# A change to a kernel

A Trainium2 kernel in raw Bass. Each change is traced through the code before it is run; then its result is given, and at the end why.

## The inputs

From the reference program:

~~~python
D_MODEL = 1024
BATCH = 1
SEQ = 256
DEPTH = 2
N_EVEN = (DEPTH + 1) // 2
N_ODD = DEPTH // 2
POOL_DIM = D_MODEL // 2
POOL_WINDOWS = (2, 4, 8, 16)
N_POOL_GROUPS = len(POOL_WINDOWS)
POOL_GROUP_DIM = POOL_DIM // N_POOL_GROUPS
MLA_HEADS = 8
QK_NOPE_DIM = 64
QK_ROPE_DIM = 32
QK_DIM = QK_NOPE_DIM + QK_ROPE_DIM
V_HEAD_DIM = 64
Q_LORA_RANK = 256
KV_LORA_RANK = 128
ROPE_BASE = 10000.0
Q_BLOCK = 128
EVEN_IN_DIM = POOL_DIM + Q_LORA_RANK + KV_LORA_RANK + QK_ROPE_DIM
EVEN_MIX_DIM = POOL_DIM + MLA_HEADS * V_HEAD_DIM
LRU_WIDTH = D_MODEL
LRU_HEADS = 4
LRU_HEAD_DIM = LRU_WIDTH // LRU_HEADS
CONV_WIDTH = 4
LRU_C = 8.0
MEM_TOKENS = 256
MEM_HEADS = 4
MEM_HEAD_DIM = D_MODEL // MEM_HEADS
D_FF = -(-8 * D_MODEL // (3 * 256)) * 256
RMS_EPS = 1e-6
NEG_INF = -1e30
CHUNK = 64
N_MIXERS = 2
N_HEADS = 16
HEAD_DIM = D_MODEL // N_HEADS
IDX_HEADS = 8
IDX_DIM = 64
TOPK_MAX = 256
ROPE_THETA = 10000.0
SSM_GROUP = 16
N_GROUPS = D_MODEL // SSM_GROUP
SSM_STATE = 64
def setup_inputs(seed=0):
    out = dict(first_inputs(seed))
    for name, value in second_inputs(seed + 1).items():
        if name != "x":
            out[name + "_2"] = value
    return out
def setup_inputs(seed=0):
    import zlib
    import numpy as np
    out = dict(_drawn_inputs(seed))
    spreads = {}
    factors = {'ev_norm': 3.595,
     'ev_pool_scale': 3.606,
     'ev_q_norm': 8.0,
     'ev_kv_norm': 7.825,
     'od_norm': 5.236,
     'od_b_rgate': 8.0,
     'od_b_igate': 8.0,
     'xa_norm_x': 8.0,
     'xa_norm_mem': 8.0,
     'ffn_norm': 2.735,
     'norm_mix_2': 5.742,
     'norm_ffn_2': 6.466,
     'attn_q_gain_2': 8.0,
     'attn_k_gain_2': 8.0,
     'ssm_a_re_2': 64.0,
     'ssm_a_im_2': 37.552,
     'ssm_log_dt_2': 45.096,
     'ssm_b_re_2': 48.36,
     'ssm_b_im_2': 49.944,
     'ssm_c_re_2': 49.672,
     'ssm_c_im_2': 54.312,
     'ffn_conv_b_2': 6.893}
    for name, (base, spread) in spreads.items():
        noise = np.random.default_rng([zlib.crc32(name.encode()), seed]).standard_normal(out[name].shape)
        drawn = base * np.exp(spread * noise) if base else spread * noise
        out[name] = __import__('jax').numpy.asarray(drawn.astype(out[name].dtype))
    for name, factor in factors.items():
        out[name] = (out[name] * factor).astype(out[name].dtype)
    return out
~~~

## The kernel

This version passes the check below. Parts that the changes do not touch are left out, as marked.

~~~python
from contextlib import ExitStack
import concourse.bass as bass
import numpy as np
from concourse import mybir
F32 = mybir.dt.float32
I32 = mybir.dt.int32
ALU = mybir.AluOpType
ACT = mybir.ActivationFunctionType
AX = mybir.AxisListType
P = 128
S = 256
D = 1024
KD = D // P
FF = 2816
KF = FF // P
MLA_H, NOPE, ROPE, VH = 8, 64, 32, 64
MEM_H, MEM_D = 4, 256
DSA_H, DSA_D, IDX_H = 16, 64, 8
STATE_TILES = 32
TOPK = 64
RING = 4
SLOT = 1024
EPS = 1e-6
NEG = -1e30
PICKED = -3e38
ROUND = 12582912.0
LOG2E = 1.4426950408889634
LN2_HI, LN2_LO = 0.693359375, -2.12194440e-4
TWO_PI = [6.28125, float(np.float32(2 * np.pi - 6.28125) // 2.0**-21 * 2.0**-21)]
TWO_PI.append(2 * np.pi - TWO_PI[0] - TWO_PI[1])
STAGES = [
    ("ev_in", 8, 8), ("xk0", 8, 8), ("q_up", 2, 8), ("xv0", 4, 2), ("kv_up", 1, 6), ("pool", 1, 4), ("xv0b", 4, 2),
    ("att0", 0, 4),
    ("ev_out", 8, 8), ("xq0", 8, 8), ("att1", 0, 8), ("xo0", 8, 8),
    ("up0", 44, 44), ("down0", 24, 8),
    ("od_xb", 8, 8), ("gates", 4, 16), ("od_gate", 8, 8), ("od_out", 8, 8),
    ("xq1", 8, 8), ("ada_rows0", 0, 1), ("xk1", 8, 8), ("xv1", 4, 2), ("xv1b", 4, 2), ("ada_cols0", 0, 1), ("att2", 0, 8),
    ("xo1", 8, 8),
    ("up1", 44, 44), ("ada_rows1", 0, 1), ("down1", 24, 8), ("ada_cols1", 0, 1),
    ("dki", 1, 1), ("dqi", 4, 4), ("dwi", 0, 1), ("dk", 8, 8), ("dq", 8, 8), ("dv", 4, 2), ("dvb", 4, 2), ("att3", 0, 8),
    ("do", 8, 8),
    ("up2", 44, 44), ("down2", 24, 8),
    ("s5", 0, 8), ("glu", 16, 16),
    ("up3", 44, 44), ("down3", 24, 8),
]
SLOT0, TILE0 = {}, {}
_s = _t = 0
for _name, _n, _m in STAGES:
    SLOT0[_name], TILE0[_name] = _s, _t
    _s, _t = _s + _n, _t + _m
NSLOTS = -(-_s // RING) * RING
COUNT = {name: (n, m) for name, n, m in STAGES}
ADA_TWICE = (3, 5, 8, 12, 15, 18)
ADA_UP0 = (0, 1, 1) + tuple(k for k in range(2, 21) if k not in (9, 17))
ADA_SLOTS = [
    ("ev_out", range(8)), ("xq0", (1, 2, 3, 4, 5, 6, 7, 7)), ("xo0", range(8)),
    ("up0", [2 * k + e for e, k in zip((0, 0, 1) + (0,) * 17, ADA_UP0)]),
    ("od_xb", (0, 1)),
    ("xq1", (0, 1)), ("xk1", range(8)), ("xv1", range(8)), ("xo1", range(0, 8, 2)),
    ("up1", [2 * k + e for k in range(22) for e in range(2 if k in ADA_TWICE else 1)]),
]
ADA_AFTER = [SLOT0[_name] + i for _name, _at in ADA_SLOTS for i in _at]
N_ADA = len(ADA_AFTER)
assert N_ADA == 96 and ADA_AFTER == sorted(ADA_AFTER)
N_WIDE = 44
ADA_HOME = [a % (4 if a < N_WIDE else 2) for a in range(N_ADA)]
ADA_TURN = [ADA_HOME[:a].count(ADA_HOME[a]) + 1 for a in range(N_ADA)]
ADA_FREE = [max((b + 1 for b in range(a) if ADA_HOME[b] == ADA_HOME[a]), default=0) for a in range(N_ADA)]
FAST = [(f"down{i}", 4, 3) for i in range(4)]
CHUNK0, FAST_SLOT = {}, {}
_chunks = 0
for _name, _m, _c in FAST:
    CHUNK0[_name] = _chunks
# ... lines 74 to 86 stand in the diff
PARTS0, _n = {}, 0
for _name in ("q_up", "kv_up", "pool", "gates"):
    PARTS0[_name] = _n
    _n += COUNT[_name][1]
COLS = [
    ("ev_norm", 8), ("pool_scale", 4), ("q_norm", 2), ("kv_norm", 1), ("od_norm", 8), ("conv_w", 32),
    ("conv_b", 8), ("b_r", 8), ("b_i", 8), ("lam", 8), ("xa_x", 16), ("xa_mem", 16), ("ffn_norm", 16),
    ("final_norm", 8), ("c", 8), ("ada_b", 96), ("norm_mix", 16), ("norm_ffn", 16), ("q_gain", 1),
    ("k_gain", 1), ("d_skip", 8), ("fconv_w", 2 * 3 * 44), ("fconv_b", 88), ("w_i", 64),
    ("a_re", 32), ("a_im", 32), ("log_dt", 32),
    ("ident", 128), ("headsum", 128), ("turn", 128), ("tri", 384), ("chunk", 384), ("freq", 2), ("sign", 1),
    ("pool_inv", 64), ("time", 256), ("pick", 63), ("wi_sum", 8),
]
COL0, _n = {}, 0
for _name, _m in COLS:
    COL0[_name] = _n
    _n += _m
NCOLS = _n
FIRST_COLS = 16
CHUNK = 4
CHUNKS = S // CHUNK
S5_ORDER = list(reversed(range(KD)))
EV_ORDER = (7, 5, 3, 1, 6, 4, 2, 0)
HEADS = (MLA_H, MEM_H, MEM_H, DSA_H)
class Attention:
    def __init__(self, n, causal, scale, heads_per_tile, tiles_per_head):
        self.n, self.causal, self.scale = n, causal, scale
        self.heads, self.unit0 = HEADS[n], sum(HEADS[:n])
        self.tile0 = TILE0[f"att{n}"]
        self.heads_per_tile, self.tiles_per_head = heads_per_tile, tiles_per_head
        self.keys = (P, S) if causal else (S, S)
        self.first = (0, self.keys[0])
        self.width = sum(self.keys)
        self.turned_at = {(0, 0): 0, (0, 1): P, (1, 1): S} if causal else \
            {(c, b): c * S + b * P for c in range(2) for b in range(2)}
    def tiles(self, h):
        return [self.tile0 + self.tiles_per_head * h + i for i in range(self.tiles_per_head)]
ATT = [
    Attention(0, True, (NOPE + ROPE) ** -0.5, 2, 1),
    Attention(1, False, MEM_D**-0.5, 1, 2),
    Attention(2, False, MEM_D**-0.5, 1, 2),
    Attention(3, True, DSA_D**-0.5, 2, 1),
]
class Link:
    def __init__(self, eng, sem):
        self.eng, self.sem, self.n = eng, sem, 0
    def __call__(self, ins):
        self.n += 1
        ins.then_inc(self.sem, 1)
        self.eng.wait_ge(self.sem, self.n)
def at(buf, k, n=1, lo=0, hi=P):
    if isinstance(k, int):
        return buf[lo:hi, k * S:(k + n) * S]
    return buf[lo:hi, bass.ds(k * S, n * S)]
def build_program(nc, stream, ada_in, ssm_in, cols_in, x_in, mem_in, pos_in, out):
    with ExitStack() as ctx:
        def sb(name, width, dt=F32):
            return ctx.enter_context(nc.sbuf_tensor(name, [P, width], dt))
        def sem(name):
            return ctx.enter_context(nc.semaphore(name))
        ring = [sb(f"ring{i}", SLOT) for i in range(RING)]
        cols = sb("cols", NCOLS)
        ones = sb("ones", P)
        X = sb("X", KD * S)
# ... lines 151 to 214 left out
        acc_free = sem("acc_free")
# ... lines 216 to 318 left out
        def mid_sum_homes(i, c):
            first = probs if c == 0 else (M, chunk_tab, None, M)[i] if c == 1 else None
            if first is not None:
# ... lines 322 to 338 left out
        def sum_uses(name, n, e):
            return 4 * (CHUNK0[name] + n) + sum_order(n).index(e) + 1
# ... lines 341 to 348 left out
        def _(sp):
# ... lines 350 to 381 left out
            for n, k in enumerate(DOWN_ORDER):
# ... lines 383 to 386 left out
        def _(pe):
# ... lines 388 to 397 left out
            def bank_free(tile):
                pe.wait_ge(acc_free, tile + 1)
            def product(dst, w, src, cols_per=P, first=True, last=True, fresh=None, order=None):
                order = order or range(len(src) - 1, -1, -1)
                for n, (k, r) in enumerate((k, src[k]) for k in order):
                    if fresh is not None and n % 2 == 0:
# ... lines 404 to 407 left out
            def first_tile(name, src, arrived, base):
                w = slot_in(name, 0)
                bank_free(TILE0[name])
# ... lines 411 to 415 left out
            def linear(name, src, fresh=None, first=0, between=None, order=None):
                n = COUNT[name][0]
                for k in range(first, n):
                    w = slot_in(name, k)
                    bank_free(TILE0[name] + k)
                    b = acc[(TILE0[name] + k) % 4]
                    product(b[:, 0:S], w, [at(src, i) for i in range(KD)], fresh=fresh if k == first else None,
                            order=order if k > first else None).then_inc(slot_used, 1)
# ... lines 424 to 440 left out
            def lead(tiles, src, width=S, last=KD - 1, whole=False, second=None):
                before = outs[0]
                outs[0] += 4
                for j, (name, tile) in enumerate(tiles):
                    w = slot_in(name, tile)
                    t = TILE0[name] + tile
                    bank_free(t)
# ... lines 448 to 457 left out
            def late_lead(tiles, src, width=S, whole=False, second=None):
                before = outs[0]
                outs[0] += 4
                for js, rows in ((range(2), DOWN_ORDER[0:6]), (range(2), DOWN_ORDER[6:8]), (range(2, len(tiles)), DOWN_ORDER)):
                    for j in js:
# ... lines 463 to 465 left out
                        bank_free(t)
                        for k in rows:
# ... lines 468 to 470 left out
                            mm = nc.tensor.matmul(acc[t % 4][:, 0:width], w[:, k * P:(k + 1) * P], src(k, width),
                                                  start=k == 0, stop=k == DOWN_ORDER[-1])
                        if rows[-1] == DOWN_ORDER[-1]:
                            mm.then_inc(slot_used, 1)
                        elif j == 1:
                            sums(DOWN_ORDER[-1], whole, second)
                return before
            def value_rows(name, src, n):
                t, k = TILE0[name], n % 8
                if k == 0:
                    bank_free(t + 1)
# ... lines 482 to 517 left out
            def down(name):
                i = int(name[-1])
                for j in range(4):
                    t = TILE0[name] + 2 * j
                    bank_free(t + 1)
# ... lines 523 to 533 left out
                            pe.wait_ge(s5_local, 8)
                        block_product(a[:, 0:P], w[:, 0:h * P], x[0][0], first=first)
                        block_product(a[:, 2 * P:3 * P], w[:, h * P:2 * h * P], x[1][0])
                        if j == 0:
                            pe.wait_ge(mid_sums, 3 * i + c + 1)
                        if c < 2:
                            block_product(b[:, P:2 * P], w2[:, h * P:2 * h * P], d4, first=first).then_inc(slot_used, 2)
                        for e in sum_order(3 * j + c):
                            if c == 2 and e == 0:
                                block_product(b[:, P:2 * P], w2[:, h * P:2 * h * P], d4, first=first).then_inc(slot_used, 2)
                            dst, d = ((b[:, 0:P], d3), (b[:, 2 * P:3 * P], x[0][1]), (a[:, P:2 * P], d2), (corner, x[1][1]))[e]
                            pe.wait_ge(weight_sums, 4 * n + e + 1)
                            block_product(dst, summed_weights(name, 3 * j + c)[e], d, first=first and j == 3 and e == 3,
                                          last=last and e in ((1, 2, 3) if j == 3 else (1, 3))).then_inc(weight_sums_used, 1)
            def ada_rows_of(layer):
                pe.wait_ge(ada_summed, layer + 1)
                t = TILE0[f"ada_rows{layer}"]
                bank_free(t)
                for r in range(12):
                    for e in range(4):
                        n = 12 * e + r
                        mm = nc.tensor.matmul(acc[t % 4][32 * e:32 * e + 32, 0:P], col("pick", 31 - r, 32),
                                              ada_acc[:, n * P:(n + 1) * P], start=r == 0, stop=r == 11)
                mm.then_inc(ada_turn, 1)
            def ada_cols_of(layer):
                pe.wait_ge(ada_rows_out, layer + 1)
                t = TILE0[f"ada_cols{layer}"]
                bank_free(t)
                nc.tensor.transpose(acc[t % 4][:, 0:P], ada_rows[:], ident).then_inc(ada_turn, 1)
            def added_product(dst, w, x, first=False):
                for k in range(len(x)):
                    mm = nc.tensor.matmul(dst, w[:, k * P:(k + 1) * P], x[k], start=first and k == 0, stop=k == len(x) - 1,
                                          skip_group_check=True)
                return mm
            def token_tiles(src, e, half):
                return [src[:, (4 * e + k) * S + half * HALF:(4 * e + k) * S + half * HALF + HALF] for k in range(4)]
            def quick_pair(name, j, src):
                q, t = QUICK_AT[name, j], TILE0[name] + 2 * j
                w, w2 = slot_in(name, 2 * j), slot_in(name, 2 * j + 1)
                bank_free(t + 1)
                a, b = acc[t % 4], acc[(t + 1) % 4]
                chain, side, lower = a[:, P:2 * P], b[:, 0:P], b[:, P:2 * P]
                s1, s2, s3, s4 = quick_weights(q)
                t1, t2, t3, t4 = ([home[:, k * P:(k + 1) * P] for k in range(4)] for home in token_homes)
                added_product(chain, w[:, 0:512], token_tiles(src, 0, 0), first=True).then_inc(pair_steps, 1)
                added_product(side, w[:, 512:1024], token_tiles(src, 1, 0), first=True).then_inc(slot_used, 1)
                if j == QUICK[name][0]:
                    pe.wait_ge(token_sums, list(QUICK).index(name) + 1)
                pe.wait_ge(pair_sums, 4 * q + 2)
                pe.wait_ge(parts_kept, 4 * q + 1)
                added_product(chain, s2, t2).then_inc(pair_steps, 1)
                pe.wait_ge(pair_sums, 4 * q + 3)
                added_product(lower, s3, t3).then_inc(pair_steps, 1)
                pe.wait_ge(parts_kept, 4 * q + 2)
                added_product(chain, s1, t1).then_inc(pair_steps, 1)
                pe.wait_ge(parts_kept, 4 * q + 3)
                added_product(lower, w2[:, 512:1024], t4).then_inc(slot_used, 1)
                pe.wait_ge(pair_sums, 4 * q + 4)
                pe.wait_ge(parts_kept, 4 * q + 4)
                added_product(chain, s4, token_tiles(src, 1, 1)).then_inc(pair_steps, 1)
            def up(name, fresh, between=None):
                for k in range(2, 44):
                    if (name, k // 2) in QUICK_AT:
                        if k % 2 == 0:
                            quick_pair(name, k // 2, H)
                        continue
                    w = slot_in(name, k)
                    bank_free(TILE0[name] + k)
                    product(acc[(TILE0[name] + k) % 4][:, 0:S], w, [at(H, i) for i in range(KD)],
                            fresh=fresh if k == 2 else None).then_inc(slot_used, 1)
                    if between:
                        between(k)
            def attention(a, q_of, k_of, v_of, tiles_in):
                n = a.heads
                def scores(h):
                    g = a.unit0 + h
                    pe.wait_ge(acc_free, tiles_in(h))
                    if g >= 2:
                        pe.wait_ge(att_masked, g - 1)
                        pe.wait_ge(att_exp, g - 1)
                    for b in range(2):
                        lo, nk = a.first[b], a.keys[b]
                        qs, ks = q_of(h, b), k_of(h, nk)
                        for i, (q, k) in enumerate(zip(qs, ks)):
                            mm = nc.tensor.matmul(score[g % 2][:, lo:lo + nk], q, k, start=i == 0, stop=i == len(qs) - 1)
                    mm.then_inc(att_scores, 1)
                def turn(h):
                    g = a.unit0 + h
                    pe.wait_ge(att_probs, g + 1)
                    if g >= 2:
                        pe.wait_ge(att_copied, g - 1)
                    for (c, b), to in a.turned_at.items():
                        lo = (g % 3) * 2 * S + a.first[b] + c * P
                        mm = nc.tensor.transpose(turned[g % 2][:, to:to + P], probs[:, lo:lo + P], ident)
                    mm.then_inc(att_turned, 1)
                def weigh(h):
                    g = a.unit0 + h
                    pe.wait_ge(att_copied, g + 1)
                    if h == 0:
                        pe.wait_ge(acc_free, 4 + a.tile0)
                    bank_free(a.tiles(h)[-1])
                    for i, t in enumerate(a.tiles(h)):
                        for c in range(2):
                            to = (g % 2) * 2 * S + c * S
                            mm = nc.tensor.matmul(acc[t % 4][:, 0:S], v_of(h, c, i), probs_t[:, to:to + S],
                                                  start=c == 0, stop=c == 1)
                    mm.then_inc(att_pv, 1)
                for s in range(n + 3):
                    if s < n:
                        scores(s)
                    if 2 <= s < n + 2:
                        turn(s - 2)
                    if s >= 3:
                        weigh(s - 3)
            def pair_attention(a, q_of, k_of, v_of, beside, rows):
                pairs = a.heads // 2
                def scores(p):
                    g = a.unit0 + 2 * p
                    if g:
                        pe.wait_ge(att_masked, g)
                    if g and p == 0:
                        pe.wait_ge(att_exp, g)
                    for b in range(2):
                        lo, nk = a.first[b], a.keys[b]
                        for e in range(2):
                            mm = nc.tensor.matmul(score[e][:, lo:lo + nk], q_of(2 * p + e, b), k_of(2 * p + e, nk),
                                                  start=True, stop=True)
                    mm.then_inc(att_scores, 2)
                def turn(h):
                    g = a.unit0 + h
                    pe.wait_ge(att_probs, g + 1)
                    if g >= 2:
                        pe.wait_ge(att_copied, g - 1)
                    for (c, b), to in a.turned_at.items():
                        lo = (g % 4) * a.width + a.first[b] + c * P
# ... lines 669 to 671 left out
                def weigh(p):
# ... lines 673 to 677 left out
                    if p not in (2, 3):
                        bank_free(t)
# ... lines 680 to 730 left out
            linear("ev_in", H, fresh, first=2, between=memory_sums, order=EV_ORDER)
# ... lines 732 to 738 left out
            for s in range(2):
                w = slot_in("q_up", s)
                for e in range(4):
                    t = TILE0["q_up"] + 4 * s + e
                    bank_free(t)
# ... lines 744 to 752 left out
            for p in range(MLA_H // 2):
                t = TILE0["kv_up"] + p
                bank_free(t)
                product(acc[t % 4][:, 0:S], w[:, p * P:(p + 1) * P], [at(H, 2)]).then_inc(part_done, 1)
            for b in range(2):
                t = TILE0["kv_up"] + MLA_H // 2 + b
                bank_free(t)
# ... lines 760 to 764 left out
            for g in range(4):
                t = TILE0["pool"] + g
                bank_free(t)
# ... lines 768 to 780 left out
            up("up0", lead([("up0", 0), ("up0", 1)], gained_in_ffn))
            down("down0")
            linear("od_xb", H, late_lead([("od_xb", k) for k in range(3)], gained_in_y), first=3)
            for hd in range(4):
                w = slot_in("gates", hd)
                for e in range(4):
                    t = TILE0["gates"] + 4 * hd + e
                    bank_free(t)
# ... lines 789 to 798 left out
            down("down1")
            ada_cols_of(1)
            fresh = late_lead([("dki", 0)] + [("dqi", k) for k in range(3)], gained_in_late, S + 1, second=M)
            def project(name, k, fresh=None):
                w = slot_in(name, k)
                t = TILE0[name] + k
                bank_free(t)
# ... lines 806 to 841 left out
            bank_free(t)
# ... lines 843 to 911 left out
            down("down2")
            sums(DOWN_ORDER[-1])
            def local(n):
                i, t = S5_ORDER[n], TILE0["s5"] + n
                pe.wait_ge(s5_shifted, n + 1)
                bank_free(t)
# ... lines 918 to 960 left out
            def gated(k, first, last):
                w = slot_in("glu", k)
                if first == 0:
                    bank_free(TILE0["glu"] + k)
# ... lines 965 to 1003 left out
            up("up3", lead([("up3", 0), ("up3", 1)], gained_in_ffn, S + 1))
            down("down3")
# ... lines 1006 to 1008 left out
        def _(act):
# ... lines 1010 to 1023 left out
            def norm(src, tiles, first=0, after=None, paired=None):
# ... lines 1025 to 1028 left out
                if after:
                    for n_in, k in enumerate(DOWN_ORDER if paired else range(tiles)):
# ... lines 1031 to 1041 left out
            def double_norm():
# ... lines 1043 to 1045 left out
                for n_in, k in enumerate(DOWN_ORDER):
# ... lines 1047 to 1134 left out
            def swiglu(name, i):
# ... lines 1136 to 1149 left out
                for k in range(2, 23 if i == 0 else 0):
                    t = TILE0[name] + 2 * k
                    if k > 2:
                        act.wait_ge(pair_steps, 5 * QUICK_AT[name, k - 1] + 5)
# ... lines 1154 to 1158 left out
                    if k > 2:
                        act.wait_ge(pair_out, QUICK_AT[name, k - 1] + 1)
                        nc.scalar.activation(at(pair, (k - 1) % 2)[:, 0:HALF], quick_out(QUICK_AT[name, k - 1])[:, 0:HALF],
# ... lines 1162 to 1164 left out
            def keep_parts(name, k, which):
                q, t = QUICK_AT[name, k], TILE0[name] + 2 * k
# ... lines 1167 to 1188 left out
            def quick_conv_ffn(name, layer):
                i = layer + 2
                begin(name)
                def first_tap(k):
                    act.wait_ge(ffn_mid, k + (22 * i + 1))
                    if (name, k) in QUICK_AT:
                        act.wait_ge(pair_out, QUICK_AT[name, k] + 1)
                    for e in range(2):
# ... lines 1197 to 1200 left out
                        elif (name, k) in QUICK_AT:
                            src = at(quick_out(QUICK_AT[name, k]), e)
# ... lines 1203 to 1210 left out
                for k in range(1, 24):
                    quick = (name, k) in QUICK_AT
                    if (name, k - 1) in QUICK_AT:
                        q = QUICK_AT[name, k - 1]
# ... lines 1215 to 1302 left out
            swiglu("up0", 0)
# ... lines 1304 to 1451 left out
            quick_conv_ffn("up3", 1)
# ... lines 1453 to 1472 left out
                ins = g.tensor_scalar(whole[:, st * CHUNKS:(st + 1) * CHUNKS], time, turns_lo[:, st:st + 1], None, ALU.mult)
            own(ins)
            for q in quarters:
                own(g.tensor_tensor(r[:, q], r[:, q], whole[:, q], ALU.add))
            for q in quarters:
                own(g.tensor_scalar(r[:, q], r[:, q], 0.5, -0.5, ALU.min, ALU.max))
            pool.sem_inc(s5_angle, 1)
            pool.wait_ge(s5_kernels, 1)
            own(g.memset(V, 0.0))
            own(g.memset(late[:], 0.0))
            pool.sem_inc(s5_cleared, 1)
        @block.vector
        def _(dve):
            v = nc.vector
            own = Link(dve, dve_own)
            norms = [0]
            outs = [0]
            trig = [0]
            adas = [0]
            squares = [0]
            def begin(name):
                dve.wait_ge(acc_free, 4 + TILE0[name])
            def inverse_root(out, by_sqrt=False):
                first = root[:]
                if by_sqrt:
                    first = out
                    own(v.reciprocal(out, root[:]))
                own(v.tensor_tensor(newton[:], first, first, ALU.mult))
                own(v.scalar_tensor_tensor(newton[:], newton[:], -0.5, variance[:], ALU.mult, ALU.mult))
                own(v.scalar_tensor_tensor(out, newton[:], 1.5, first, ALU.add, ALU.mult))
            def inverse_rms(out, features=D, by_sqrt=False):
                n = norms[0]
                norms[0] += 1
                dve.wait_ge(norm_sums, n + 1)
                v.tensor_scalar(variance[:], stat[:, 0:S], 1.0 / features, EPS, ALU.mult, ALU.add)\
                    .then_inc(norm_vars, 1)
                dve.wait_ge(norm_rstd, n + 1)
                inverse_root(out, by_sqrt)
            def scaled(src, tiles, factor, gain, dst, first=0, to=0, shift=None):
                for lo in reversed(range(0, tiles, 2)):
                    m = min(2, tiles - lo)
                    rows = factor.unsqueeze(1).broadcast_to([P, m, S])
                    mid = at(dst, to + lo, m)
                    own(v.tensor_tensor(by_tile(mid), by_tile(at(src, first + lo, m)), rows, ALU.mult))
                    for k in range(lo, lo + m):
                        x, y = mid[:, (k - lo) * S:(k - lo + 1) * S], at(dst, to + k)
                        ins = v.tensor_scalar(y, x, gain(k), shift(k) if shift else None,
                                              ALU.mult, *((ALU.add,) if shift else ()))
                    outs[0] += 1
                    ins.then_inc(norm_out, 1)
                dve.wait_ge(norm_out, outs[0])
            def norm(src, tiles, gain, dst, first=0, to=0, features=D):
                dve.sem_inc(norm_in, 1)
                squares[0] += 1
                inverse_rms(rstd[:], features, True)
                scaled(src, tiles, rstd[:], gain, dst, first, to)
            def whole_sums():
                squares[0] += 1
                dve.wait_ge(norm_squares, squares[0])
                own(v.tensor_tensor(SQ[:, 0:4 * S], SQ[:, 0:4 * S], SQ[:, 4 * S:8 * S], ALU.add))
                own(v.tensor_tensor(SQ[:, 0:2 * S], SQ[:, 0:2 * S], SQ[:, 2 * S:4 * S], ALU.add))
                dve.sem_inc(norm_summed, 1)
            def add_square(n, order):
# ... lines 1536 to 1545 stand in the diff
                    if dst is not gained_in_late:
                        dve.sem_inc(norm_summed, 1)
            def lead_norm(src, factor, shift=None):
                for lo in reversed(range(0, KD, 2)):
                    for k in (lo, lo + 1):
                        ins = v.tensor_tensor(at(H, k), src(k), factor, ALU.mult)
                        if shift:
                            own(ins)
                            ins = v.tensor_scalar(at(H, k), at(H, k), shift(k), None, ALU.add)
                    outs[0] += 1
                    ins.then_inc(norm_out, 1)
            def by_tile(ap):
                return ap.rearrange("p (k t) -> p k t", t=S)
            def residual(name, slots_per_tile=1, gain=None, adas_with=0, next_gain=None, gained_in=None):
                begin(name)
                for k in range(8):
                    dve.wait_ge(slot_used, RING + SLOT0[name] + slots_per_tile + k * slots_per_tile)
                    b = acc[(TILE0[name] + k) % 4][:, 0:S]
                    if gain is None:
                        v.tensor_tensor(at(X, k), b, at(X, k), ALU.add).then_inc(acc_free, 1)
                    else:
                        v.scalar_tensor_tensor(at(X, k), b, gain(k), at(X, k), ALU.mult, ALU.add)\
                            .then_inc(acc_free, 1)
                    dve.wait_ge(acc_free, 4 + TILE0[name] + k + 1)
                    gain_tile(k, next_gain, gained_in)
                    if k < adas_with:
                        ada(1)
                dve.wait_ge(acc_free, 4 + TILE0[name] + 8)
            def sum_weights(name, n):
                d, s = CHUNK0[name] + n, SLOT0[name] + 2 * n
                m = P * DOWN_TILES[n % 3]
                dve.wait_ge(loaded[s % RING], 16 * (s // RING + 1))
                dve.wait_ge(loaded[(s + 1) % RING], 16 * ((s + 1) // RING + 1))
                a11, a12 = (ring[s % RING][:, e * m:(e + 1) * m] for e in range(2))
                a21, a22 = (ring[(s + 1) % RING][:, e * m:(e + 1) * m] for e in range(2))
                s3, s1, s2, s4 = (x[:, 0:m] for x in summed_weights(name, n))
                for e, (dst, x, y, op) in enumerate(((s3, a11, a21, ALU.subtract), (s1, a21, a22, ALU.add),
                                                     (s2, s1, a11, ALU.subtract), (s4, a12, s2, ALU.subtract))):
                    if n < 2 and name in QUICK_LAST:
                        dve.wait_ge(pair_steps, 5 * (QUICK_LAST[name] + n))
                    elif n:
                        dve.wait_ge(weight_sums_used, sum_uses(name, n - (2 if name in QUICK_LAST else 1), e))
                    v.tensor_tensor(dst, x, y, op).then_inc(weight_sums, 1)
                    dve.wait_ge(weight_sums, 4 * d + e + 1)
            def sum_mids(i, c, steps=range(4)):
                (b11, b12), (b21, b22) = mid_blocks(c)
                t2, t3, t4 = (home[:, 0:P * DOWN_TILES[c]].rearrange("p (k t) -> p k t", t=HALF)
                              for home in mid_sum_homes(i, c))
                for step in steps:
                    if step == 0:
                        if i == 1 and c == 1:
                            dve.wait_ge(s5_angle, 1)
                        own(v.tensor_tensor(t3, b22, b12, ALU.subtract))
                    elif step == 1:
                        own(v.tensor_tensor(b12, b12, b11, ALU.subtract))
                    elif step == 2:
                        own(v.tensor_tensor(t2, b22, b12, ALU.subtract))
                    else:
                        own(v.tensor_tensor(t4, b21, t2, ALU.subtract))
                        dve.sem_inc(mid_sums, 1)
            def halves(ap):
                return ap.rearrange("p (q t) -> p q t", t=HALF)
            def twice(ap):
                return ap.unsqueeze(1).broadcast_to([P, 2, HALF])
# ... lines 1610 to 1624 left out
            def update(name, k, c, gain):
                if gain is None:
# ... lines 1627 to 1630 left out
                dve.wait_ge(acc_free, 4 + TILE0[name] + DOWN_ORDER.index(k) + 1)
            def paired_residual(name, gain=None, next_gain=None, gained_in=None):
                begin(name)
                for j in range(4):
                    for c in range(3):
                        n = 3 * j + c + (2 if name in QUICK_LAST else 1)
                        if n < 12:
                            sum_weights(name, n)
                    t = TILE0[name] + 2 * j
                    a, b, home = acc[t % 4][:, :], acc[(t + 1) % 4][:, :], pair_home(int(name[-1]))
                    if j and name != "down3":
                        add_square(2 * j, DOWN_ORDER)
# ... lines 1643 to 1655 left out
                    for n in (2 * j, 2 * j + 1):
                        k = DOWN_ORDER[n]
                        if name != "down3":
                            gain_tile(k, next_gain, gained_in, DOWN_ORDER)
                        if name == "down1" and n >= 2:
                            own(v.tensor_tensor(at(M, 0), at(M, 0), at(M, DOWN_ORDER[n - 1]), ALU.add))
# ... lines 1662 to 1912 left out
            def sum_pair(name, j):
                q, s = QUICK_AT[name, j], SLOT0[name] + 2 * j
# ... lines 1915 to 1925 left out
            def combine_pair(name, j, tiles_apart):
                q, t = QUICK_AT[name, j], TILE0[name] + 2 * j
# ... lines 1928 to 1937 left out
            def quick_swiglu(name, layer):
                def gated_tile(k):
                    dve.wait_ge(silu_done, k + (22 * layer + 1))
                    own(v.tensor_tensor(at(FFN, k), at(pair, k % 2), quick_out(QUICK_AT[name, k])[:, P:3 * P], ALU.mult))
# ... lines 1942 to 1951 left out
                sum_weights(f"down{layer}", 0)
                gated_tile(21)
                sum_weights(f"down{layer}", 1)
            def swiglu(name, layer):
# ... lines 1956 to 1996 left out
                else:
                    sum_weights(f"down{layer}", 0)
# ... lines 1999 to 2003 left out
                paired_residual(f"down{layer}", next_gain=(lambda k: fm_gain[:, k:k + 1]) if layer else (lambda k: col("od_norm", k)),
# ... lines 2005 to 2013 left out
            def conv_ffn(layer, s5=False):
# ... lines 2015 to 2021 left out
                    for e in range(2):
                        c = k + (22 if e == 0 else 0)
                        b = acc[(TILE0[name] + 2 * k + e) % 4]
                        if k == 0:
                            b = at(FFN, 10 + e)
                            shifted_lead_tile(name, e, b, rstd[:])
                            dve.sem_inc(lead_out, 1)
                        z = (2 * (k % 2) + e) * S
                        dve.wait_ge(conv_first, k * 2 + (8 + 44 * layer + e + 1))
                        own(v.scalar_tensor_tensor(pair[:, z + 1:z + S], b[:, 0:S - 1],
                                                   col("fconv_w", c + (3 * layer + 1) * 44),
                                                   pair[:, z + 1:z + S], ALU.mult, ALU.add))
                        own(v.scalar_tensor_tensor(pair[:, z + 2:z + S], b[:, 0:S - 2],
                                                   col("fconv_w", c + 3 * layer * 44),
                                                   pair[:, z + 2:z + S], ALU.mult, ALU.add))
                        dve.sem_inc(acc_free, 1)
                    dve.wait_ge(silu_done, k + (44 + (8 if layer else 0) + 22 * layer + 1))
                    own(v.tensor_tensor(at(FFN, k), at(pair, 2 * (k % 2)), at(pair, 2 * (k % 2) + 1), ALU.mult))
                    dve.sem_inc(ffn_mid, 1)
                    if k in (8, 16):
                        sum_mids(layer + 2, k // 8 - 1)
                sum_weights(f"down{layer + 2}", 0)
                sum_mids(layer + 2, 2)
                paired_residual(f"down{layer + 2}", lambda k: mod_col(layer, 5, k))
                if s5:
                    own(v.memset(probs[:, 0:4 * S].rearrange("p (q c) -> p q c", c=CHUNKS)[:, :, 0:1], 0.0))
                    dve.sem_inc(s5_kernels_out, 1)
            def quick_conv_ffn(layer):
                name, i = f"up{layer + 2}", layer + 2
                inverse_rms(rstd[:])
                lead_norm(gained_in_ffn, rstd[:], lambda k: mod_col(layer, 3, k))
                begin(name)
                def taps(k):
                    for e in range(2):
                        c = k + (22 if e == 0 else 0)
                        quick = (name, k) in QUICK_AT
                        b = at(FFN, 10 + e) if k == 0 else at(quick_out(QUICK_AT[name, k]), e) if quick else \
                            acc[(TILE0[name] + 2 * k + e) % 4]
                        z = (2 * (k % 2) + e) * S
                        dve.wait_ge(conv_first, k * 2 + (8 + 44 * layer + e + 1))
                        own(v.scalar_tensor_tensor(pair[:, z + 1:z + S], b[:, 0:S - 1], col("fconv_w", c + (3 * layer + 1) * 44),
                                                   pair[:, z + 1:z + S], ALU.mult, ALU.add))
                        own(v.scalar_tensor_tensor(pair[:, z + 2:z + S], b[:, 0:S - 2], col("fconv_w", c + 3 * layer * 44),
                                                   pair[:, z + 2:z + S], ALU.mult, ALU.add))
                        if not quick and k:
                            dve.sem_inc(acc_free, 1)
                    dve.sem_inc(taps_out, 1)
                def gated_tile(k):
                    dve.wait_ge(silu_done, k + (44 + 8 + 22 + 1))
                    own(v.tensor_tensor(at(FFN, k), at(pair, 2 * (k % 2)), at(pair, 2 * (k % 2) + 1), ALU.mult))
                    dve.sem_inc(ffn_mid, 1)
                for e in range(2):
                    shifted_lead_tile(name, e, at(FFN, 10 + e), rstd[:])
                    dve.sem_inc(acc_free, 1)
                    dve.sem_inc(lead_out, 1)
                for k in range(1, 22):
                    late_taps = (name, k - 1) in QUICK_AT
                    if not late_taps:
                        taps(k - 1)
                    if k == 1:
                        sum_tokens(H)
                    if k == 2:
                        gated_tile(0)
                    if k < 21 and (name, k + 1) in QUICK_AT:
# ... lines 2086 to 2091 stand in the diff
                        taps(k - 1)
                    if (name, k) in QUICK_AT:
# ... lines 2094 to 2100 stand in the diff
                sum_mids(i, 2)
                paired_residual(f"down{i}", lambda k: mod_col(layer, 5, k))
            def drive_powers(half, j, temps):
                dst = big[:, 2048:10240].rearrange("p (s e j c) -> p s e j c", e=2, j=CHUNK, c=32)
                dst = dst[:, 16 * half:16 * half + 16]
                re, im = (by_state(drive_in[:, e * 1024 + half * 512:e * 1024 + half * 512 + 512]) for e in range(2))
                t0, t1 = by_state(temps[:, 0:512]), by_state(temps[:, 512:1024])
                if j < CHUNK - 1:
                    pr, pi = (x[:, 16 * half:16 * half + 16].unsqueeze(2).broadcast_to([P, 16, 32])
                              for x in pw[CHUNK - 1 - j])
                    own(v.tensor_tensor(t0, re, pr, ALU.mult))
                    own(v.tensor_tensor(t1, im, pi, ALU.mult))
                    own(v.tensor_tensor(dst[:, :, 0, j, :], t0, t1, ALU.add))
                    own(v.tensor_tensor(t0, re, pi, ALU.mult))
                    own(v.tensor_tensor(t1, im, pr, ALU.mult))
                    own(v.tensor_tensor(dst[:, :, 1, j, :], t0, t1, ALU.subtract))
                else:
                    own(v.tensor_copy(dst[:, :, 0, j, :], re))
                    own(v.tensor_scalar(dst[:, :, 1, j, :], im, -1.0, None, ALU.mult))
                dve.sem_inc(s5_padded, 1)
            def output_powers(l, part):
                if l == part == 0:
                    dve.wait_ge(c_in, 16)
                dst = c_pow[part].rearrange("p (s l c) -> p s l c", l=CHUNK, c=32)[:, :, l, :]
                re, im = (by_state(V[:, e * 1024:e * 1024 + 1024]) for e in range(2))
                t0, t1 = by_state(SQ[:, 0:1024]), by_state(SQ[:, 1024:2048])
                pr, pi = (x.unsqueeze(2).broadcast_to([P, 32, 32]) for x in pw[l + 1])
                own(v.tensor_tensor(t0, re, pi if part else pr, ALU.mult))
                own(v.tensor_tensor(t1, im, pr if part else pi, ALU.mult))
                own(v.tensor_tensor(dst, t0, t1, ALU.add if part else ALU.subtract))
                dve.sem_inc(s5_powers, 1)
            def skip_terms(tiles):
                dve.wait_ge(s5_local, 8)
                for i in tiles:
                    k0 = kernels(i, 0)
                    own(v.scalar_tensor_tensor(k0, ident, col("d_skip", i), k0, ALU.mult, ALU.add))
            v.memset(ones[:], 1.0).then_inc(ones_set, 1)
            dve.sem_inc(ffn_mid, 2)
            dve.wait_ge(gains_in, 16)
            dve.sem_inc(norm_in, 1)
            for k in range(KD):
                if k % 2 == 0:
                    dve.wait_ge(x_loaded[k // 2], 16)
                ins = v.tensor_scalar(gained_in_ffn(k), at(X, k), col("ev_norm", k), None, ALU.mult).then_inc(gained, 1)
            whole_sums()
            inverse_rms(rstd[:], by_sqrt=True)
            dve.sem_inc(norm_in, 1)
            lead_norm(gained_in_ffn, rstd[:])
            dve.wait_ge(params_in, 16)
            begin("ev_in")
            for k in range(2):
                lead_tile("ev_in", k, at(Y, k))
            whole_sums()
            inverse_rms(mem_rstd)
            scaled(MEM, KD, mem_rstd, lambda k: col("xa_mem", k), M)
            dve.wait_ge(cond_done, 1)
            dve.wait_ge(pos_loaded, 16)
            own(v.tensor_copy(pos_f, pos_i))
            own(v.tensor_scalar(keep, at(pos_f, 0), 0.0, None, ALU.not_equal))
            own(v.tensor_scalar(restart, at(pos_f, 0), 0.0, None, ALU.is_equal))
            for i in range(2):
                own(v.tensor_scalar(at(late, 4 + i), at(pos_f, i), col("freq", i), None, ALU.mult))
                for e in range(2):
                    wrapped(at(late, 2 * i + e), at(late, 4 + i), at(late, 6), e == 0)
# ... lines 2165 to 2216 left out
            swiglu("up0", 0)
# ... lines 2218 to 2467 left out
def _tiles(w, order=None):
# ... lines 2469 to 2552 left out
~~~

## The check

Each version is built for the chip and then run in the instruction-level simulator with its race detector on. The run must end, and the outputs must be finite and agree with the reference within bounds. A version can fail by a data race, a semaphore race, a deadlock, NaN or inf, wrong values, a read of memory that it has not written, or a refusal by the build. The simulator fills memory that was never written with NaN and refuses most reads of bytes that still belong to an earlier tile.

## Change 1, to the kernel above

~~~diff
--- before.py
+++ after.py
@@ -74,13 +74,13 @@
     for _j in range(_m * _c):
         FAST_SLOT[SLOT0[_name] + 2 * _j] = FAST_SLOT[SLOT0[_name] + 2 * _j + 1] = _chunks + _j
     _chunks += _m * _c
-QUICK = {"up0": range(2, 22), "up3": range(3, 21)}
+QUICK = {"up0": range(2, 22), "up3": [k for k in range(3, 19) if k not in (9, 14)]}
 QUICK_AT, QUICK_SLOT = {}, {}
 for _name, _js in QUICK.items():
     for _j in _js:
         QUICK_SLOT[SLOT0[_name] + 2 * _j] = QUICK_SLOT[SLOT0[_name] + 2 * _j + 1] = QUICK_AT[_name, _j] = len(QUICK_AT)
 HALF = P
-MID_STEPS = {10: ((0, 0), (0, 1)), 12: ((0, 2),), 14: ((0, 3),), 18: ((1, 0), (1, 1)), 20: ((1, 2),), 21: ((1, 3),)}
+MID_STEPS = {11: ((0, 0),), 13: ((0, 1), (0, 2)), 15: ((0, 3),), 18: ((1, 0), (1, 1)), 19: ((1, 2), (1, 3))}
 DOWN_TILES = (4, 4, 3)
 QUICK_LAST = {f"down{n[-1]}": max(q for (m, _), q in QUICK_AT.items() if m == n) for n in QUICK}
 DOWN_ORDER = (0, 1, 2, 3, 4, 5, 7, 6)
@@ -1536,10 +1536,12 @@
                 dve.wait_ge(norm_squares, squares[0] + n)
                 own(v.tensor_tensor(at(SQ, 0), at(SQ, 0), at(SQ, order[n - 1]), ALU.add))
             def gain_tile(k, gain, dst, order=range(KD)):
+                n = order.index(k)
+                if n >= 2 and order is not DOWN_ORDER and n == KD - 1:
+                    add_square(n, order)
                 if gain:
                     v.tensor_scalar(dst(k), at(X, k), gain(k), None, ALU.mult).then_inc(gained, 1)
-                n = order.index(k)
-                if n >= 2 and (n % 2 or order is not DOWN_ORDER):
+                if n >= 2 and (n % 2 if order is DOWN_ORDER else n < KD - 1):
                     add_square(n, order)
                 if n == KD - 1:
                     squares[0] += KD
@@ -2086,6 +2088,8 @@
                         sum_pair(name, k + 1)
                     if k == 20:
                         sum_weights(f"down{i}", 0)
+                    if k == 21:
+                        sum_weights(f"down{i}", 1)
                     if k > 2:
                         gated_tile(k - 2)
                     if late_taps:
@@ -2094,7 +2098,6 @@
                         combine_pair(name, k, True)
                     for c, step in MID_STEPS.get(k, ()):
                         sum_mids(i, c, (step,))
-                sum_weights(f"down{i}", 1)
                 gated_tile(20)
                 taps(21)
                 gated_tile(21)
~~~

### Trace

1. Hunks, in order.
- `QUICK["up3"]` becomes 3–8, 10–13, 15–18: 14 pairs instead of 18. Pairs 9, 14, 19 and 20 become plain. Touched: `QUICK_AT`, `QUICK_SLOT`, `QUICK_LAST`, acc banks, `pair_steps`.
- `MID_STEPS` moves the `sum_mids` steps to k = 11, 13, 15, 18, 19.
- `gain_tile`: in the default order, the n = 7 `add_square` moves ahead of the gain multiply. Touched: SQ, `norm_squares`, `gained`, `norm_summed`.
- `sum_weights(down3, 1)` moves from after the loop to k = 21.

2. Indices. up0 has q 0–19. For up3, k=3 gives q=20, k=8 gives 25, k=10 gives 26, k=13 gives 29, k=15 gives 30, k=18 gives 33. q stays contiguous, so the `4 * q + 2` and `5 * q` counts have no holes. `QUICK[name][0]` is 3 and works on a list. `QUICK_LAST["down3"]` goes from 37 to 33; both are odd, so a home chosen by q parity keeps its relation to chunks 0 and 1.

3. Is `acc_free` still raised in tile order around plain pair 9? At k=8 `combine_pair(8)` runs. At k=9 come `sum_pair(10)`, `gated_tile(7)` and `taps(8)`, with no free for a quick tile. At k=10, `late_taps` is false, so `taps(9)` frees twice first; `combine_pair(10)` follows. On PE, `bank_free` for tiles 18 and 19 needs tiles 14 and 15 (pair 7, combined at k=7). Pair 10 waits on tile 21, hence pair 8. The order is monotone; pair 14 repeats it. The free inside `combine_pair` is left out, but its call positions fit.

4. Can `taps(9)` wait on something later? It waits `conv_first` of 9; `first_tap(9)` waits `ffn_mid` 9+67 = 76. The base is 66 plus the initial 2, so eight gated tiles (0–7) are needed. `gated_tile(7)` ran at k=9. `gated_tile(8)` at k=10 needs `silu_done` of 8, whose taps ran at k=9. No DVE wait points forward. The ACT loop body is partly left out; its two kinds of transition, plain to quick (2→3) and quick to plain (20→21), already occurred.

5. `sum_pair(10)` at k=9 presumably needs slots 20 and 21, which follow slots 16 and 17 of pair 8 in the four-slot ring. Pair 8 had its sums issued at k=7, and its combine at k=8. Pair 11's slots follow plain pair 9, whose products need only pair 7's banks. No cycle appears; the exact `sum_pair` waits are left out.

6. Tail. At k=19, late `taps(18)`; at k=20, `taps(19)`, then `sum_weights(0)`. That wants slots 44 and 45, behind slots 40 and 41: pair 20, whose banks need pair 18's free, given at k=18. At k=21, `taps(20)`, then `sum_weights(1)` wants slots 46 and 47, behind pair 21. Tiles 42 and 43 need tiles 38 and 39, freed by `taps(19)` at k=20. Neither wait depends on `gated_tile(19)`, which follows, so there is no deadlock.

7. Are the summed-weight homes free? `dve.wait_ge(pair_steps, 5 * (QUICK_LAST[name] + n))` gives 165 for n=0, which is all pairs through q=32, and 170 for n=1, through q=33. Each pair raises `pair_steps` five times, the last after the s4 read. `weight_sums` stays in order 0, then 1, so the `4 * d + e + 1` targets hold.

8. Mid sums. For c=0, FFN tiles 0–7 are needed: gated through k−2 = 9 at k=11, enough. For c=1, tiles 8–15: gated through 16 at k=18. Each c gets steps 0, 1, 2, 3 once, in order, and so one `mid_sums` increment each; c=2 stays after tile 21. For c=1 the home is M; steps 2 and 3 now land at k=19, after `taps(18)`, the last quick read on DVE. Earlier steps only move later, except (1,2) and (1,3).

9. `gain_tile`: could the moved `add_square(7, order)` wait on tile 7? It waits `squares[0] + 7`, that is tiles 0–6, and adds `order[6]`, tile 6, already finished. `squares[0] += KD` still comes after. For `DOWN_ORDER`, n = 3, 5, 7 stay as before. Each n from 2 to 7 runs once.

10. `norm_summed` now follows an unawaited gain multiply. The SQ add is closed by `own`, so the SQ signal is sound. Does DVE read the last gained tile too early? The Trainium skill warns that DRAIN does not protect a same-engine read after write. `lead_norm` reads it only after `inverse_rms`, whose `inverse_root` issues several `own` waits on later DVE instructions. `gained` rides the writing instruction for other engines. Closed where that path is printed; PE's use of `gained` in `lead` is partly left out.

11. Forecast: no fault found. The riskiest new access is `sum_weights(down3, 1)` overwriting the last quick weight home while quick work drains; the `pair_steps` wait of 170 closes it. The remaining doubt is the omitted ACT loop with isolated plain pairs. A pass is expected.

Verdict before the run: it passes the check (chance of passing: 82 in 100).

### Result

The version failed with a semaphore race.

~~~text
SemaphoreRace: PE (I-8296) waits for semaphore $123 acc_free >= 417, which can be met by Activation (I-10464) (incremented it to 417) and also by DVE (I-15880) (incremented it to 418): on hardware the wait may pass after either.
~~~

## Trying a fix

`TILE0["up3"]` is 376, so PE's wait for `acc_free >= 417` is `bank_free` of plain tile 40 in `up`. It counts the first of pair 18's two frees. The message gives 417 to Activation and 418 to DVE: the frees come from two engines, and either may pass the wait. The new `QUICK["up3"]` makes pairs 19 and 20 plain, so tile 40 waits on quick pair 18 with no quick pair between. Plain tiles 18, 28 and 38 each follow a quick pair, whose `parts_kept` waits likely order one of the older frees first; before the change tile 42 did too. The repair must make the first plain tile wait for both frees, as `quick_pair` does with `bank_free(t + 1)`. Doing so in `up` covers every such pair and keeps the new pair list.

~~~diff
--- before.py
+++ after.py
@@ -599,5 +599,6 @@
                         continue
                     w = slot_in(name, k)
-                    bank_free(TILE0[name] + k)
+                    both = k % 2 == 0 and (name, k // 2 - 2) in QUICK_AT
+                    bank_free(TILE0[name] + k + (1 if both else 0))
                     product(acc[(TILE0[name] + k) % 4][:, 0:S], w, [at(H, i) for i in range(KD)],
                             fresh=fresh if k == 2 else None).then_inc(slot_used, 1)
~~~

Tile 40 now waits for 418, both frees of pair 18, so their order no longer matters. The next free, 419, comes from `taps(19)`, after DVE's own 418 and after ACT's first tap, likely behind its 417; pair 10 already has this shape. Nothing up to `combine_pair(18)` needs tile 40, so no deadlock is added. The risks are left-out ACT ordering and a hidden fault in the moved mid or weight sums. Chance of passing: 80 in 100.

The patched version passed the check.

The run confirms that waiting for 418 at tile 40 clears the reported race, and that no second fault stops the check; the patched version was not run on a chip. The patch cures the fault and keeps the pair list. It gives up starting tile 40's product after one release. The same raise at tiles 18, 28 and 38 was not tested alone. "Must" is too strong: another wait that orders both releases would also serve. The protection by `parts_kept` and ACT's order rest on left-out lines.

## Why change 1 failed

The rule that decides the case is in the message: a wait must not be one that either of two unordered increments can meet. An increment that the wait does not count is safe when it is ordered after the wait, or after the increments that the wait counted, or when earlier waits already order the releases that the wait needs. Before the change, the quick pair between likely had one of the two older releases ordered before the plain tile's wait, enough to meet its value.

On a chip, with the releases unordered, PE may write tile 416's bank while the other engine still uses it; the Trainium skill's PSUM page makes that a collision. That was not run.

The trace in hindsight. Step 6 went wrong: "pair 20, whose banks need pair 18's free, given at k=18" treats two releases as one and names only DVE's side. Step 3 asked whether `acc_free` rises "in tile order", but counted values without asking which engine raises each one, and ran only pairs 9 and 14.

Step 4 took "quick to plain (20→21)" as already covered. That case had one plain pair at the end; two plain pairs in a row after a quick one were new.

The printed code pointed at it: `quick_pair` uses `bank_free(t + 1)` for the whole pair, while the plain branch of `up` uses `bank_free(TILE0[name] + k)`. Listing each plain pair with its neighbours two and one before leaves pair 20 as the only one with a quick pair two before and a plain pair one before. The recounted figures 165, 170 and 76 hold.

To carry over. When a change makes a tile plain whose bank was last used by a pair that two engines release on one counter, check that its wait covers both releases, that the first release is the one that frees the tile's bank and the second is ordered after it or after the wait, or that earlier waits already order the releases that the tile needs. Do this for each new sequence of neighbours.
